# A change to a kernel

A Trainium2 kernel in raw Bass. Each change is traced through the code before it is run; then its result is given, and at the end why.

## The inputs

From the reference program:

~~~python
D_MODEL = 2048
BATCH = 1
SEQ = 128
DEPTH = 2
DEC_BATCH = 1
DEC_SEQ = 128
PAST_LEN = 128
GRID_W = 64
ROPE_THETA = 10000.0
Q_BLOCK = 128
EPS = 1e-6
HEAD_DIM = 128
N_EVEN = (DEPTH + 1) // 2
N_ODD = DEPTH // 2
DA_HEADS = 8
DA_SUB = HEAD_DIM // 2
GQ_HEADS = 8
GQ_KV_HEADS = 2
GQ_REP = GQ_HEADS // GQ_KV_HEADS
ML_HEADS = 8
ML_DK = 128
ML_DV = 128
ML_CHUNK = 64
ML_CONV = 3
MLA_HEADS = 8
MLA_Q_RANK = 512
MLA_KV_RANK = 256
MLA_NOPE = 128
MLA_ROPE = 64
MLA_V = 128
D_FF = 5632
FFN_CONV = 3
EVEN_WIDTHS = (DA_HEADS * HEAD_DIM, DA_HEADS * HEAD_DIM, DA_HEADS * HEAD_DIM,
               GQ_HEADS * HEAD_DIM, GQ_KV_HEADS * HEAD_DIM, GQ_KV_HEADS * HEAD_DIM)
ODD_WIDTHS = (ML_HEADS * ML_DK, ML_HEADS * ML_DK, ML_HEADS * ML_DV, ML_HEADS * ML_DV,
              4 * ML_HEADS, MLA_Q_RANK, MLA_KV_RANK, MLA_ROPE)
EVEN_IN = sum(EVEN_WIDTHS)
ODD_IN = sum(ODD_WIDTHS)
EVEN_MIX = DA_HEADS * HEAD_DIM + GQ_HEADS * HEAD_DIM
~~~

The reference program's inputs, by name, type and shape:

~~~text
x_prompt: float32 [1, 128, 2048]
x_sample: float32 [1, 128, 2048]
cache_da_k: float32 [1, 1, 8, 2, 128, 64]
cache_da_v: float32 [1, 1, 8, 128, 128]
cache_gq_k: float32 [1, 1, 2, 128, 128]
cache_gq_v: float32 [1, 1, 2, 128, 128]
cache_mla_ckv: float32 [1, 1, 128, 256]
cache_mla_kpe: float32 [1, 1, 128, 64]
state_ml_C: float32 [1, 1, 2, 8, 128, 128]
state_ml_n: float32 [1, 1, 2, 8, 128]
state_ml_m: float32 [1, 1, 2, 8]
c: float32 [1, 2048]
c_ctx: float32 [2048]
norm1_g: float32 [2, 2048]
norm2_g: float32 [2, 2048]
w_mod: float32 [2, 2048, 12288]
b_mod: float32 [2, 12288]
even_w_in: float32 [1, 2048, 4608]
even_w_out: float32 [1, 2048, 2048]
da_lambda: float32 [1, 4, 64]
da_subln_g: float32 [1, 128]
gq_q_norm_g: float32 [1, 128]
gq_k_norm_g: float32 [1, 128]
odd_w_in: float32 [1, 2048, 4960]
odd_w_out: float32 [1, 2048, 2048]
ml_conv_w: float32 [1, 3, 2048]
ml_conv_b: float32 [1, 2048]
ml_gate_b: float32 [1, 32]
ml_norm_g: float32 [1, 128]
mla_q_norm_g: float32 [1, 512]
mla_w_uq: float32 [1, 512, 1536]
mla_kv_norm_g: float32 [1, 256]
mla_w_ukv: float32 [1, 256, 2048]
ffn_w_up: float32 [2, 2048, 11264]
ffn_conv_w: float32 [2, 3, 11264]
ffn_conv_b: float32 [2, 11264]
ffn_w_down: float32 [2, 5632, 2048]
final_norm_g: float32 [2048]
~~~

## The kernel

This version passes the check below. Parts that the changes do not touch are left out, as marked.

~~~python
from contextlib import ExitStack
import concourse.bass as bass
import numpy as np
from concourse import mybir
F32 = mybir.dt.float32
F32R = mybir.dt.float32r
ALU = mybir.AluOpType
ACT = mybir.ActivationFunctionType
X_AXIS = mybir.AxisListType.X
P = 128
D = 2048
KD = D // P
T = 128
NT = 2 * T
DEPTH = 2
GRID_W = 64
EPS = 1e-6
HEADS = 8
KV_HEADS = 2
SUB = 64
Q_RANK, KV_RANK = 512, 256
NOPE = 128
D_FF = 5632
KF = D_FF // P
EVEN_TILES = 36
LAM_INIT = 0.8 - 0.6
MASKED = -1.0e30
RAW = 8
SPLIT = 4
CHUNKS = 2
SLABW = 512
GROUP = SLABW // P
# ... lines 33 to 39 stand in the diff
C_SEL = 1280
C_SUM = 1408
C_COLUMN = 1410
NCONST = 1441
QUAD = 32
# ... lines 45 to 83 left out
PCOL = {}
# ... lines 85 to 88 left out
NPAR = _at
# ... lines 90 to 127 left out
        self.sem, self.base = sem, 0
    def at(self, n):
        return self.base + n
    def advance(self, n):
        self.base += n
def wait(eng, sem, value):
    if not isinstance(value, int) or value > 0:
        eng.wait_ge(sem, value)
class Phase:
    def __init__(self, load, iters, groups, per_group, mods=0, iter0=0, by_halves=True):
        self.load, self.iters, self.groups, self.per_group, self.mods, self.iter0 = \
# ... lines 139 to 149 left out
        self.own_at = [s for s, slab in enumerate(self.seq) if slab[0] == "own"]
# ... lines 151 to 156 left out
        self.before = [("own", 0)] * RAW
# ... lines 158 to 166 left out
    def group(self, i, g):
        return self.group0 + i * self.groups + g
    def half(self, i, g):
        return self.half0 + i * self.groups + g
    def mod_group(self, i, j):
        return self.mod0 + i * self.mods + j
    def loads_of(self, slot):
        return (self.slabs - slot + RAW - 1) // RAW if self.slabs > slot else 0
    def first_bank(self, g):
        return 2 * ((self.group0 + g) % 2)
# ... lines 177 to 179 left out
    for n, ph in enumerate(phases):
        ph.own0, ph.group0, ph.mod0, ph.half0 = own, group, mod, half
        ph.slot0, ph.before = list(held), list(last)
# ... lines 183 to 192 left out
        ph.next = phases[n + 1] if n + 1 < len(phases) else None
# ... lines 194 to 203 left out
def over(ap, n):
    return ap.unsqueeze(len(ap.shape)).broadcast_to([*ap.shape, n])
def trunk(nc, ins, outs):
    ctx = ExitStack()
    with ctx:
        def sb(name, shape, dt=F32, scope=ctx):
            return scope.enter_context(nc.sbuf_tensor(name, shape, dt))
        def tally(name):
            return Tally(ctx.enter_context(nc.semaphore(name)))
        raw = sb("raw", [P, RAW, CHUNKS, SLABW])
# ... lines 214 to 216 left out
        const = sb("const", [P, NCONST])
        par = sb("par", [P, NPAR])
        mod = sb("mod", [P, DEPTH, 6 * KD, 2])
        norm_gain = sb("norm_gain", [P, DEPTH, 2, KD, 2])
# ... lines 221 to 226 stand in the diff
        ident = const[:, C_IDENT:C_IDENT + P]
        ones = const[:, C_ONES:C_ONES + P]
        landed = [tally(f"landed{s}") for s in range(RAW)]
        hi_done = tally("hi_done")
        lo_done = tally("lo_done")
        slab_used = tally("slab_used")
        mod_used = tally("mod_used")
        half_ready = tally("half_ready")
# ... lines 235 to 240 stand in the diff
        tap = [tally(f"tap{n}") for n in range(3)]
        silu_done = tally("silu_done")
        act_done = tally("act_done")
# ... lines 244 to 249 left out
        pool_step = tally("pool_step")
# ... lines 251 to 271 left out
        ph = {
            "mod": Phase(None, 4, 0, 0, mods=2),
            "even_in": Phase(plain(ins["even_w_in"], 0, 2), 4, 2, KS, mods=2),
            "even_in_end": Phase(plain(ins["even_w_in"], 8, 1), 1, 1, KS),
            ("out", 0): Phase(plain(ins["even_w_out"], 0, 2), 2, 2, KS, mods=2),
            ("up", 0): Phase(plain(ins["ffn_w_up0"], 0, 2), 2, 2, KS, mods=2),
# ... lines 278 to 323 left out
        def slab_landed(f, i, s):
            slot = s % RAW
            return landed[slot].sem, 16 * (f.slot0[slot] + i * f.loads_of(slot) + s // RAW + 1)
        def split_hi(act, f, i, o):
            q, s = f.own(i, o), f.own_at[o]
            act.wait_ge(*slab_landed(f, i, s))
            wait(act, slab_used.sem, q - SPLIT + 1)
            act.activation(w_hi[:, o % SPLIT], raw[:, s % RAW], ACT.Copy).then_inc(hi_done.sem, 1)
        def split_lo(dve, f, i, o):
            q, s = f.own(i, o), f.own_at[o]
            dve.wait_ge(hi_done.sem, q + 1)
# ... lines 335 to 347 stand in the diff
                    elif not last:
                        due = f, i + 1, ahead - owns
                    else:
                        due = f.next, 0, ahead - owns
                    if due[0] is not None:
                        split(eng, *due)
                        if also:
                            also(eng, *due)
            rolled(eng, f.iters, body)
            if not owns:
                for o in range(SPLIT):
                    split(eng, f.next, 0, o)
            return left_over(f, places)
# ... lines 361 to 364 left out
        def run_pieces(f, places, i, s, first, left=()):
# ... lines 366 to 377 left out
        def product_stream(pe, f, slab_products, left):
            places = placed(f, [], [None] * 3 + [lambda i, j: turn_mod(pe, f, i, j)])
            def body(i, first, last):
                for s, (kind, g, k) in enumerate(f.seq):
# ... lines 382 to 384 left out
                    else:
                        o = f.own_at.index(s)
                        pe.wait_ge(lo_done.sem, f.own(i, o) + 1)
                        if k == 0:
                            out = 2 * (f.group(i, g) - 1)
                            wait(pe, summed.sem, out - 1 if f.by_halves else out)
# ... lines 391 to 395 left out
                    run_pieces(f, places, i, s, first, left)
            rolled(pe, f.iters, body)
# ... lines 398 to 421 stand in the diff
            dve.wait_ge(rows_turned.sem, f.mod_group(i, j) + 1)
# ... lines 423 to 429 stand in the diff
        def tile_region(first_bank, t, rows=P):
            return banks[0:rows, first_bank + t // 2, NT * (t % 2):NT * (t % 2) + NT]
        def three_products(pe, made, hi, lo, x_hi, x_lo, start, stop, t):
# ... lines 433 to 436 left out
        def tile_products(pe, slot, first_bank, moving, start, stop, out):
            for t in range(GROUP):
                made = tile_region(first_bank, t)
# ... lines 440 to 453 left out
        with ExitStack() as scope:
# ... lines 455 to 457 left out
            first = ph[order[0]]
            with nc.Block() as block:
                @block.sync
                def _(sp):
                    sp.dma_start(par[:], ins["params"]).then_inc(small_in.sem, 16)
                    sp_first(sp, first)
                @block.gpsimd
# ... lines 465 to 470 stand in the diff
                    act.dma_start(lam_rows[:], ins["da_lambda"].rearrange("a b c -> a (b c)")
                                  .broadcast_to([P, 4 * SUB])).then_inc(lam_in.sem, 16)
# ... lines 473 to 482 left out
                def _(dve):
# ... lines 484 to 495 left out
                    dve.tensor_scalar(lam[:], lam[:], LAM_INIT, None, ALU.add).then_inc(dve_step.sem, 1)
# ... lines 497 to 499 left out
                    pe.wait_ge(act_step.sem, 1)
            small_in.advance(16)
# ... lines 502 to 563 stand in the diff
                    act.activation(xs[:, 4 * b:4 * b + 4, 0:NT], src[:, 4 * b:4 * b + 4], ACT.Copy).then_inc(A.sem, 1)
            def on_dve(dve):
                for b in range(4):
                    dve.wait_ge(A.sem, A.at(1 + b))
                    dve.tensor_tensor(xs[:, 4 * b:4 * b + 4, NT:2 * NT], src[:, 4 * b:4 * b + 4],
                                      xs[:, 4 * b:4 * b + 4, 0:NT].bitcast(F32), ALU.subtract).then_inc(V.sem, 1)
            return dict(act=on_act, dve=on_dve, steps=(4, 4, 0),
                        ready=lambda pe, k: pe.wait_ge(V.sem, V.at(1 + CHUNKS * k // 4)))
        def project(phases, operands, act_pieces, dve_pieces, moving=(None, None, None, None), products=None,
                    before=None):
# ... lines 574 to 590 left out
            with nc.Block() as block:
# ... lines 592 to 597 left out
                def _(act):
                    ahead("act", act)
                    left = []
                    for n, f in enumerate(phases):
# ... lines 602 to 608 stand in the diff
                def _(dve):
                    ahead("dve", dve)
                    left = []
                    for n, f in enumerate(phases):
# ... lines 613 to 619 stand in the diff
                def _(pe):
                    ahead("pe", pe)
                    left = []
                    for n, f in enumerate(phases):
                        own = products and products[n]
                        if own:
                            left = product_stream(pe, f, lambda i, s, g, k, f=f, own=own: own(pe, f, i, s, g, k), left)
                        else:
                            left = split_products(pe, f, operands[n], lambda i, o, f=f: ready(pe, f, i, o), left)
                    for _, call in left:
# ... lines 630 to 635 stand in the diff
            return banks[0:rows, f.first_bank(g) + n, :].rearrange("p (t n) -> p t n", t=2)
        def products_done(eng, f, i, g, n):
            if n == 0:
                eng.wait_ge(half_ready.sem, f.half(i, g) + 1)
            else:
                eng.wait_ge(slab_used.sem, group_used(f, i, g))
        def copy_out(dst, first=0):
            def piece(act, f, i, g):
                tile0 = first + GROUP * (i * f.groups + g)
                for n in range(2):
                    products_done(act, f, i, g, n)
# ... lines 647 to 668 stand in the diff
                for n in range(2):
                    products_done(act, f, i, g, n)
                    act.activation(u[:, 2 * n:2 * n + 2], half_made(f, g, n), ACT.Copy
                                   ).then_inc(summed.sem, 1)
            def middle(act, f, i, g):
                act.wait_ge(summed.sem, 2 * f.group(i, g) + 2)
                y_free(act, f, i, g)
                for t in range(GROUP):
                    mid = act.activation(y[:, g % 2, t], u[:, t], ACT.Identity, bias=bias(f, i, g, t),
                                         scale=weight(f, i, g, 1, t))
                mid.then_inc(tap[0].sem, 1)
            def neighbour(which):
                to, frm = ((1, 0), None, (0, 1))[which]
                before, after = (tap[0], tap[1]) if which == 0 else (tap[1], tap[2])
                def piece(dve, f, i, g):
                    dve.wait_ge(before.sem, before.at(count(f, i, g) + 1))
                    for t in range(GROUP):
                        yt = y[:, g % 2, t].rearrange("p (s n) -> p s n", s=2)[:, :, to:to + T - 1]
                        ut = u[:, t].rearrange("p (s n) -> p s n", s=2)[:, :, frm:frm + T - 1]
                        added = dve.scalar_tensor_tensor(yt, ut, weight(f, i, g, which, t), yt, ALU.mult, ALU.add)
# ... lines 689 to 702 stand in the diff
                bias_col = PCOL["ffn_conv_b"] + l * 2 * KF
                def column(base):
                    return lambda f, i, g, t: par[:, tiles_at(base + g * KF + t + GROUP * (i + f.iter0), 1)]
                def weight(f, i, g, which, t):
                    return column(conv_col + which * 2 * KF)(f, i, g, t)
                def y_free(act, f, i, g):
                    wait(act, act_done.sem, act_done.at(i + f.iter0))
                def silu(act, f, i, g):
                    if g == 0:
                        act.wait_ge(tap[2].sem, tap[2].at(f.group(i, g) - ups[0].group0 + 1))
                        act.activation(y[:, 0], y[:, 0], ACT.Silu).then_inc(silu_done.sem, 1)
                def multiply(dve, f, i, g):
                    if g == 1:
                        dve.wait_ge(tap[2].sem, tap[2].at(f.group(i, g) - ups[0].group0 + 1))
                        dve.wait_ge(silu_done.sem, silu_done.at(i + f.iter0 + 1))
                        dve.tensor_tensor(acts[:, tiles_at(GROUP * (i + f.iter0), GROUP), :], y[:, 0], y[:, 1], ALU.mult
                                          ).then_inc(act_done.sem, 1)
# ... lines 720 to 725 left out
                def moving_hi(act, f, i, s):
                    if s < f.per_group and isinstance(i, int) and i == 0:
                        act.wait_ge(act_done.sem, act_done.at(chunk0(s) // GROUP + 1))
                    act.activation(xs[:, slot_of(s), 0:NT], acts[:, chunk0(s):chunk0(s) + CHUNKS], ACT.Copy
                                   ).then_inc(mov_hi.sem, 1)
                def moving_lo(dve, f, i, s):
                    dve.wait_ge(mov_hi.sem, mov_hi.at(i * f.slabs + s + 1))
# ... lines 733 to 747 stand in the diff
                    t.advance(iters)
                mov_hi.advance(down.iters * down.slabs)
                mov_lo.advance(down.iters * down.slabs)
        def out_projection(l, mix):
            f = ph["out", l]
# ... lines 753 to 759 stand in the diff
            n = src.shape[1]
            flat = work.rearrange("p n t -> p (n t)")
            sq = flat[:, 0:n * NT].rearrange("p (n t) -> p n t", n=n)
            rows = P if together else n
# ... lines 764 to 969 left out
                            act.activation(w, w, ACT.Exp, scale=k["scale"]).then_inc(exped.sem, 1)
# ... lines 971 to 994 left out
        def even_layer(l):
            with ExitStack() as outer:
                mix = sb("mix0", [P, 2 * HEADS, NT], scope=outer)
                with ExitStack() as scope:
                    qkv = sb("qkv", [P, EVEN_TILES, NT], scope=scope)
                    kv_cache = sb("kv_cache", [P, 2, 10, P], scope=scope)
                    def load_cache(sp):
                        sp.dma_start(kv_cache[:, 0], ins["k_cache"]).then_inc(small_in.sem, 16)
# ... lines 1003 to 1015 stand in the diff
                        work = sb("work0", [P, 10, NT], scope=inner)
                        feature_rms(qkv[:, QB:KB + KV_HEADS], work,
                                    [(slice(0, HEADS), par[:, PCOL["gq_q_norm_g"]:PCOL["gq_q_norm_g"] + 1], 1.0),
# ... lines 1019 to 1072 left out
        VM, OM, QD, KV, PE_T = 0, 8, 16, 20, 22
        def mlstm(kq, prj, gates, mix):
            R = 2 * HEADS
            NEG_M, Z, A_, EM, WG = range(5)
            with ExitStack() as scope:
# ... lines 1078 to 1081 left out
                qa = sb("qa", [P, R, T], scope=scope)
# ... lines 1083 to 1088 left out
                with ExitStack() as inner:
                    gs, ex, lf, bs = (qa[0:R, a:b] for a, b in ((0, 4), (4, 6), (6, 8), (8, 10)))
# ... lines 1091 to 1097 stand in the diff
                    with nc.Block() as block:
                        @block.sync
                        def _(sp):
                            sp.dma_start(c0[:], ins["state"]).then_inc(small_in.sem, 16)
                            sp.wait_ge(V.sem, V.at(9))
                            sp.dma_start(outs["new_ml_m"], ms[0:HEADS, :, T - 1],
                                         allow_slow_non_contiguous=True).then_inc(stored.sem, 16)
# ... lines 1105 to 1111 stand in the diff
                            dve.tensor_scalar(gates[:], gates[:], gate_b[:], None, ALU.add).then_inc(V.sem, 1)
                            dve.tensor_scalar(kq[:, 0:HEADS], kq[:, 0:HEADS], P ** -0.5, None, ALU.mult)
                            dve.wait_ge(E.sem, E.at(1))
# ... lines 1115 to 1119 left out
                            dve.tensor_scalar(lf, f_rows, 0.0, None, ALU.min).then_inc(V.sem, 1)
                            dve.wait_ge(A.sem, A.at(2))
                            dve.wait_ge(V.sem, V.at(4))
                            dve.tensor_tensor(lf, lf, ex, ALU.subtract).then_inc(V.sem, 1)
# ... lines 1124 to 1130 stand in the diff
                            dve.wait_ge(V.sem, V.at(7))
                            for d in range(2):
                                sn = dve.tensor_tensor_scan(mm_[:, d], zz[:, d], zz[:, d], m0[:, d:d + 1],
                                                            ALU.max, ALU.max)
                            sn.then_inc(V.sem, 1)
                            dve.wait_ge(V.sem, V.at(8))
                            dve.tensor_tensor(ms[:], bs, mm_[:], ALU.add).then_inc(V.sem, 1)
# ... lines 1138 to 1341 left out
        def latent_attention(prj, mix):
            KEYS = 3 * T
            with ExitStack() as scope:
# ... lines 1345 to 1349 left out
                with ExitStack() as inner:
# ... lines 1351 to 1419 left out
                    def ukv_keys(act, f, i, g):
                        act.wait_ge(slab_used.sem, group_used(f, i, g))
                        act.activation(kn[:, 4 * g:4 * g + 4], banks[:, 0:4, 0:KEYS], ACT.Copy).then_inc(part_copied.sem, 2)
                    def ukv_values(dve, f, i, g):
                        dve.wait_ge(part_copied.sem, 2 * g + 2)
                        dve.tensor_copy(vt[:, :, 4 * g:4 * g + 4], banks[:, 4:7, :].rearrange("p t (h n) -> p t h n", h=4)
                                        ).then_inc(summed.sem, 2)
# ... lines 1427 to 1433 stand in the diff
                    def one(pe, h, out):
                        tok = slice(T * stream, T * stream + T)
# ... lines 1436 to 1445 left out
        def odd_layer(l):
            with ExitStack() as outer:
                mix = sb("mix1", [P, 2 * HEADS, NT], scope=outer)
                with ExitStack() as scope:
                    prj = sb("prj", [P, 23, NT], scope=scope)
                    gates = sb("gates", [4 * HEADS, NT], scope=scope)
                    with ExitStack() as rec:
# ... lines 1453 to 1460 stand in the diff
                            def column(base):
                                return lambda f, i, g, t: par[:, tiles_at(base + GROUP * (i * f.groups + g) + t, 1)]
# ... lines 1463 to 1466 left out
                            def y_free(act, f, i, g):
                                wait(act, silu_done.sem, silu_done.at(count(f, i, g) - 1))
# ... lines 1469 to 1483 left out
                            def tail_copy(act, f, i, g):
# ... lines 1485 to 1490 left out
                                else:
                                    act.activation(prj[:, QD + 3:QD + 5], half_made(f, g, 0), ACT.Copy)
                                    act.activation(prj[:, QD + 5], half_made(f, g, 1)[:, 0], ACT.Copy)
                                    act.activation(prj[0:SUB, PE_T], half_made(f, g, 1, SUB)[:, 1], ACT.Copy
                                                   ).then_inc(summed.sem, 2)
                            act_pieces, dve_pieces = convolution(u, y, weight, column(PCOL["ml_conv_b"]), count,
                                                                 y_free)
                            project([fq, ph["odd_vo"], ph["odd_tail"]],
                                    [lambda s, k: xs[:, CHUNKS * k:CHUNKS * k + CHUNKS]] * 3,
# ... lines 1500 to 1509 stand in the diff
            ffn(l)
# ... lines 1511 to 1556 stand in the diff
          "odd_w_out", "ml_conv_w", "ml_conv_b", "ml_gate_b", "ml_norm_g", "mla_q_norm_g", "mla_w_uq",
          "mla_kv_norm_g", "mla_w_ukv", "ffn_w_up", "ffn_conv_w", "ffn_conv_b", "ffn_w_down", "final_norm_g")
# ... lines 1559 to 1561 left out
def returned(r):
# ... lines 1563 to 1565 left out
    made = (y[0], y[1], da_k[None, None], r["new_da_v"].transpose(1, 0, 2)[None, None],
# ... lines 1567 to 1584 left out
~~~

## The check

Each version is built for the chip and then run in the instruction-level simulator with its race detector on. The run must end, and the outputs must be finite and agree with the reference within bounds. A version can fail by a data race, a semaphore race, a deadlock, NaN or inf, wrong values, a read of memory that it has not written, or a refusal by the build. The simulator fills memory that was never written with NaN and refuses most reads of bytes that still belong to an earlier tile.

## Change 1, to the kernel above

~~~diff
--- before.py
+++ after.py
@@ -33,7 +33,7 @@
 MOD_SLABS = KD // CHUNKS
 BATCH = 4
 MOD_GROUPS = 6 * D // SLABW
-MOD_ROWS, MOD_COLS = 4, 6
+MOD_BANK, SPREAD_BANK, SUM_BANK = 4, 6, 7
 C_IDENT, C_ONES, C_ROT_SUB, C_ROT_HD = 0, 128, 256, 384
 C_COS_SUB, C_SIN_SUB, C_COS_HD, C_SIN_HD = 512, 640, 768, 896
 C_MASK = 1024
@@ -221,6 +221,9 @@
         cond = sb("cond", [P, KD, QUAD])
         mod_rows = sb("mod_rows", [P, 2, SLABW])
         lam = sb("lam", [P, 1])
+        sums = sb("sums", [P, NT])
+        rt = sb("rt", [P, 2])
+        spare = sb("spare", [P, 1])
         gate_b = sb("gate_b", [4 * HEADS, 1])
         m0 = sb("m0", [2 * HEADS, 2])
         banks = ctx.enter_context(nc.psum_tensor("banks", [P, 8, 512], F32))
@@ -235,6 +238,18 @@
         part_copied = tally("part_copied")
         summed = tally("summed")
         resid = tally("resid")
+        squared = tally("squared")
+        paired = tally("paired")
+        folded = tally("folded")
+        norm_summed = tally("norm_summed")
+        norm_mean = tally("norm_mean")
+        norm_root = tally("norm_root")
+        norm_inv = tally("norm_inv")
+        norm_spread = tally("norm_spread")
+        normed = tally("normed")
+        modulated = tally("modulated")
+        xs_hi = tally("xs_hi")
+        xs_lo = tally("xs_lo")
         rows_out = tally("rows_out")
         rows_turned = tally("rows_turned")
         mod_done = tally("mod_done")
@@ -335,13 +350,15 @@
             wait(dve, slab_used.sem, q - SPLIT + 1)
             dve.tensor_tensor(w_lo[:, o % SPLIT], raw[:, s % RAW], w_hi[:, o % SPLIT].bitcast(F32),
                               ALU.subtract).then_inc(lo_done.sem, 1)
-        def split_stream(eng, f, split, places, also=None, left=()):
+        def split_stream(eng, f, split, places, also=None, left=(), beside=None):
             owns = len(f.own_at)
             def body(i, first, last):
                 for s, (kind, g, k) in enumerate(f.seq):
                     run_pieces(f, places, i, s, first, left)
                     if kind == "mod":
                         continue
+                    if beside and first:
+                        beside(eng, f.own_at.index(s))
                     ahead = f.own_at.index(s) + SPLIT
                     if ahead < owns:
                         due = f, i, ahead
@@ -398,24 +415,23 @@
             return left_over(f, places)
         def mod_products(pe, f, i, s, j, k):
             if k == 0:
-                wait(pe, rows_out.sem, f.mod_group(i, j) - 1)
+                wait(pe, mod_done.sem, f.mod_group(i, j) - 1)
             for c in range(CHUNKS):
                 n = CHUNKS * k + c
                 quad = QUAD * (n % QUADS)
-                mm = pe.matmul(banks[quad:quad + QUAD, MOD_ROWS + j % 2, :], cond[:, n, :], raw[:, s % RAW, c, :],
+                mm = pe.matmul(banks[quad:quad + QUAD, MOD_BANK + j % 2, :], cond[:, n, :], raw[:, s % RAW, c, :],
                                start=n < QUADS, stop=n >= KD - QUADS)
             return mm
         def copy_mod_rows(act, f, i, j):
             n = f.mod_group(i, j)
             act.wait_ge(mod_used.sem, f.mod_slab(i, MOD_SLABS * j + MOD_SLABS - 1) + 1)
             wait(act, rows_turned.sem, n - 1)
-            act.activation(mod_rows[:, j % 2, :], banks[:, MOD_ROWS + j % 2, :], ACT.Copy).then_inc(rows_out.sem, 1)
+            act.activation(mod_rows[:, j % 2, :], banks[:, MOD_BANK + j % 2, :], ACT.Copy).then_inc(rows_out.sem, 1)
         def turn_mod(pe, f, i, j):
             n = f.mod_group(i, j)
             pe.wait_ge(rows_out.sem, n + 1)
-            wait(pe, mod_done.sem, n - 1)
             for t in range(GROUP):
-                mm = pe.matmul(banks[:, MOD_COLS + j % 2, 2 * t:2 * t + 2], mod_rows[:, j % 2, P * t:P * t + P],
+                mm = pe.matmul(banks[:, MOD_BANK + j % 2, 2 * t:2 * t + 2], mod_rows[:, j % 2, P * t:P * t + P],
                                const[:, C_SUM:C_SUM + 2], start=True, stop=True)
             mm.then_inc(rows_turned.sem, 1)
         def add_mod_bias(dve, f, i, j):
@@ -423,7 +439,7 @@
             l, tile = mod_columns(f, i, j)
             bias = par[:, PCOL["b_mod"] + l * 6 * KD:PCOL["b_mod"] + (l + 1) * 6 * KD]
             dve.tensor_tensor(mod[:, l, tiles_at(tile, GROUP), :],
-                              banks[:, MOD_COLS + j % 2, 0:2 * GROUP].rearrange("p (t s) -> p t s", s=2),
+                              banks[:, MOD_BANK + j % 2, 0:2 * GROUP].rearrange("p (t s) -> p t s", s=2),
                               over(bias[:, tiles_at(tile, GROUP)], 2), ALU.add).then_inc(mod_done.sem, 1)
         def tiles_at(n, k):
             return slice(n, n + k) if isinstance(n, int) else bass.ds(n, k)
@@ -465,6 +481,7 @@
                 def _(pool):
                     pool.wait_ge(state_in.sem, 32)
                     pool.wait_ge(tokens_in.sem, 32)
+                    pool.memset(spare[:], 0.0).then_inc(resid.sem, 8)
                 @block.scalar
                 def _(act):
                     act.dma_start(const[:], ins["constants"]).then_inc(tokens_in.sem, 16)
@@ -502,62 +519,85 @@
             act_step.advance(2)
             dve_step.advance(5)
         A, V, E = act_step, dve_step, pe_step
-        def norm_before(l, n, xs, h, r, sums):
+        PARTS, LEAD = KD // CHUNKS, 3
+        def inverse_norm():
+            def on_pe(pe):
+                pe.wait_ge(folded.sem, folded.at(8))
+                for st in range(2):
+                    mm = pe.matmul(banks[:, SUM_BANK, 2 * st:2 * st + 2], sums[:, T * st:T * st + T],
+                                   const[:, C_ONES:C_ONES + 2], start=True, stop=True)
+                mm.then_inc(norm_summed.sem, 1)
+                pe.wait_ge(norm_inv.sem, norm_inv.at(1))
+                for st in range(2):
+                    mm = pe.matmul(banks[:, SPREAD_BANK, T * st:T * st + T], over(rt[:, st], P), ident,
+                                   start=True, stop=True)
+                mm.then_inc(norm_spread.sem, 1)
+            def on_act(act):
+                act.wait_ge(norm_mean.sem, norm_mean.at(1))
+                act.activation(rt[:], rt[:], ACT.Sqrt).then_inc(norm_root.sem, 1)
+            def on_dve(dve):
+                dve.wait_ge(norm_summed.sem, norm_summed.at(1))
+                dve.tensor_scalar(rt[:].unsqueeze(2), banks[:, SUM_BANK, 0:4].rearrange("p (s n) -> p s n", s=2)[:, :, 0:1],
+                                  1.0 / D, EPS, ALU.mult, ALU.add).then_inc(norm_mean.sem, 1)
+                dve.wait_ge(norm_root.sem, norm_root.at(1))
+                dve.reciprocal(rt[:], rt[:]).then_inc(norm_inv.sem, 1)
+                dve.wait_ge(norm_spread.sem, norm_spread.at(1))
+            return on_pe, on_act, on_dve
+        def norm_over():
+            for t in (norm_summed, norm_mean, norm_root, norm_inv, norm_spread):
+                t.advance(1)
+            for t, n in ((resid, 8), (squared, 8), (paired, 7), (folded, 8)):
+                t.advance(n)
+        def norm_before(l, n, xs, h):
             gains, gain = norm_gain[:, l, n], par[:, PCOL[f"norm{n + 1}_g"] + l * KD:PCOL[f"norm{n + 1}_g"] + (l + 1) * KD]
             shifts, scales = mod[:, l, 3 * n * KD:(3 * n + 1) * KD, :], mod[:, l, (3 * n + 1) * KD:(3 * n + 2) * KD, :]
-            PARTS = ((0, 2), (2, 4), (4, 8), (8, 12), (12, 16))
-            MULTIPLIED, MODULATED, SPLIT_UP = (7, 9, 12, 15, 18), (8, 10, 13, 16, 19), (11, 14, 17, 20, 21)
-            def four(buf, b):
-                return buf[:, 4 * b:4 * b + 4]
-            def part(buf, b):
-                return buf[:, PARTS[b][0]:PARTS[b][1]]
-            def four_sum(b):
-                return sums[:, b]
+            sum_pe, sum_act, sum_dve = inverse_norm()
+            def tiles(b):
+                return slice(CHUNKS * b, CHUNKS * b + CHUNKS)
+            def modulate(act, b):
+                act.wait_ge(normed.sem, normed.at(b + 1))
+                for k in range(CHUNKS * b, CHUNKS * b + CHUNKS):
+                    for st in range(2):
+                        tile = h[:, k, T * st:T * st + T]
+                        made = act.activation(tile, tile, ACT.Identity, bias=shifts[:, k, st:st + 1],
+                                              scale=gains[:, k, st:st + 1])
+                made.then_inc(modulated.sem, 1)
+                act.wait_ge(modulated.sem, modulated.at(b + 1))
+                act.activation(xs[:, tiles(b), 0:NT], h[:, tiles(b)], ACT.Copy).then_inc(xs_hi.sem, 1)
+            def multiply(dve, b):
+                dve.tensor_tensor(h[:, tiles(b)], x[:, tiles(b)],
+                                  banks[:, SPREAD_BANK, 0:NT].unsqueeze(1).broadcast_to([P, CHUNKS, NT]), ALU.mult
+                                  ).then_inc(normed.sem, 1)
+            def low(dve, b):
+                dve.wait_ge(xs_hi.sem, xs_hi.at(b + 1))
+                dve.tensor_tensor(xs[:, tiles(b), NT:2 * NT], h[:, tiles(b)], xs[:, tiles(b), 0:NT].bitcast(F32),
+                                  ALU.subtract).then_inc(xs_lo.sem, 1)
             def on_act(act):
-                for b in range(4):
-                    act.activation(four(h, b), four(x, b), ACT.Square).then_inc(A.sem, 1)
-                act.wait_ge(V.sem, V.at(5))
-                act.activation(r[:], r[:], ACT.Sqrt).then_inc(A.sem, 1)
-                for b in range(len(PARTS)):
-                    act.wait_ge(V.sem, V.at(MODULATED[b]))
-                    act.activation(part(xs, b)[:, :, 0:NT], part(h, b), ACT.Copy).then_inc(A.sem, 1)
-            def on_pe(pe):
-                for b in range(4):
-                    pe.wait_ge(V.sem, V.at(1 + b))
-                    mm = pe.matmul(banks[:, 0, 0:NT], ones, four_sum(b), start=b == 0, stop=b == 3)
-                mm.then_inc(E.sem, 1)
+                sum_act(act)
+                for b in range(LEAD):
+                    modulate(act, b)
             def on_dve(dve):
-                for b in range(4):
-                    dve.wait_ge(A.sem, A.at(1 + b))
-                    dve.tensor_reduce(four_sum(b), four(h, b).rearrange("p k t -> p t k"), X_AXIS, ALU.add
-                                      ).then_inc(V.sem, 1)
                 dve.scalar_tensor_tensor(gains, scales, 1.0, over(gain, 2), ALU.add, ALU.mult)
-                dve.wait_ge(E.sem, E.at(1))
-                dve.tensor_scalar(r[:], banks[:, 0, 0:NT], 1.0 / D, EPS, ALU.mult, ALU.add).then_inc(V.sem, 1)
-                dve.wait_ge(A.sem, A.at(5))
-                dve.reciprocal(r[:], r[:]).then_inc(V.sem, 1)
-                dve.wait_ge(V.sem, V.at(6))
-                def low(b):
-                    dve.wait_ge(A.sem, A.at(6 + b))
-                    dve.tensor_tensor(part(xs, b)[:, :, NT:2 * NT], part(h, b), part(xs, b)[:, :, 0:NT].bitcast(F32),
-                                      ALU.subtract).then_inc(V.sem, 1)
-                for b, (k0, k1) in enumerate(PARTS):
-                    dve.tensor_tensor(part(h, b), part(x, b), r[:].unsqueeze(1).broadcast_to([P, k1 - k0, NT]), ALU.mult
-                                      ).then_inc(V.sem, 1)
-                    dve.wait_ge(V.sem, V.at(MULTIPLIED[b]))
-                    for k in range(k0, k1):
-                        for st in range(2):
-                            tile = h[:, k, T * st:T * st + T]
-                            ts = dve.tensor_scalar(tile, tile, gains[:, k, st:st + 1], shifts[:, k, st:st + 1],
-                                                   ALU.mult, ALU.add)
-                    ts.then_inc(V.sem, 1)
+                sum_dve(dve)
+                for b in range(LEAD):
+                    multiply(dve, b)
                     if b:
-                        low(b - 1)
-                low(len(PARTS) - 1)
+                        low(dve, b - 1)
+            def act_at(act, o):
+                if o + LEAD < PARTS:
+                    modulate(act, o + LEAD)
+            def dve_at(dve, o):
+                if o + LEAD < PARTS:
+                    multiply(dve, o + LEAD)
+                if o + LEAD <= PARTS:
+                    low(dve, o + LEAD - 1)
             def ready(pe, k):
-                b = max(n for n, (k0, _) in enumerate(PARTS) if k0 <= CHUNKS * k)
-                pe.wait_ge(V.sem, V.at(SPLIT_UP[b]))
-            return dict(act=on_act, pe=on_pe, dve=on_dve, steps=(10, 21, 1), ready=ready)
+                pe.wait_ge(xs_lo.sem, xs_lo.at(k + 1))
+            def over_():
+                norm_over()
+                for t in (normed, modulated, xs_hi, xs_lo):
+                    t.advance(PARTS)
+            return dict(act=on_act, pe=sum_pe, dve=on_dve, act_at=act_at, dve_at=dve_at, ready=ready, over=over_)
         def split_before(src, xs):
             def on_act(act):
                 for b in range(4):
@@ -602,7 +642,7 @@
                         left = split_stream(act, f, split_hi, placed(f, bound(act, f, act_pieces[n]),
                                                               bound(act, f, [copy_mod_rows])),
                                             also=also(moving[1]),
-                                            left=left)
+                                            left=left, beside=None if n else before.get("act_at"))
                     for _, call in left:
                         call()
                 @block.vector
@@ -613,7 +653,7 @@
                         left = split_stream(dve, f, split_lo, placed(f, bound(dve, f, dve_pieces[n]),
                                                               bound(dve, f, [None] * 5 + [add_mod_bias])),
                                             also=also(moving[2]),
-                                            left=left)
+                                            left=left, beside=None if n else before.get("dve_at"))
                     for _, call in left:
                         call()
                 @block.tensor
@@ -630,6 +670,8 @@
                         call()
             for counted, n in zip((A, V, E), before.get("steps", (0, 0, 0))):
                 counted.advance(n)
+            if "over" in before:
+                before["over"]()
         def group_used(f, i, g):
             return f.own(i, f.per_group * (g + 1) - 1) + 1
         def half_made(f, g, n, rows=P):
@@ -647,22 +689,46 @@
                     act.activation(dst[:, tiles_at(tile0 + 2 * n, 2), :], half_made(f, g, n), ACT.Copy
                                    ).then_inc(summed.sem, 1)
             return piece
-        def residual_pieces(tb, gate):
-            def multiply(dve, f, i, g):
-                wait(dve, resid.sem, f.group(i, g) - resid_skip[0])
-                tile0 = GROUP * (i * f.groups + g)
+        def square_half(act, sq, q, n):
+            act.wait_ge(resid.sem, resid.at(2 * q + n + 1))
+            if q:
+                act.wait_ge(folded.sem, folded.at(2 * q + n - 1))
+            act.activation(sq[:, 2 * n:2 * n + 2], x[:, GROUP * q + 2 * n:GROUP * q + 2 * n + 2], ACT.Square
+                           ).then_inc(squared.sem, 1)
+        def fold_half(dve, sq, q, n):
+            dve.wait_ge(squared.sem, squared.at(2 * q + n + 1))
+            a, b = sq[:, 2 * n], sq[:, 2 * n + 1]
+            if q == 0 and n == 0:
+                dve.tensor_tensor(sums[:], a, b, ALU.add).then_inc(folded.sem, 1)
+                return
+            dve.tensor_tensor(a, a, b, ALU.add).then_inc(paired.sem, 1)
+            dve.wait_ge(paired.sem, paired.at(2 * q + n))
+            dve.wait_ge(folded.sem, folded.at(2 * q + n))
+            dve.tensor_tensor(sums[:], sums[:], a, ALU.add).then_inc(folded.sem, 1)
+        def residual_pieces(tb, sq, gate):
+            def add_half(dve, f, i, g, n):
+                q = i * f.groups + g
+                products_done(dve, f, i, g, n)
+                if q:
+                    dve.wait_ge(resid.sem, resid.at(2 * q + n - 1))
+                tiles = slice(GROUP * q + 2 * n, GROUP * q + 2 * n + 2)
+                two = tb[:, 2 * n:2 * n + 2].rearrange("p t (s n) -> p t s n", s=2)
+                made = banks[:, f.first_bank(g) + n, :].rearrange("p (t s n) -> p t s n", t=2, s=2)
+                dve.tensor_tensor(two, made, over(gate[:, tiles, :], T), ALU.mult).then_inc(summed.sem, 1)
+                dve.wait_ge(summed.sem, 2 * f.group(i, g) + n + 1)
+                dve.tensor_tensor(x[:, tiles], x[:, tiles], tb[:, 2 * n:2 * n + 2], ALU.add).then_inc(resid.sem, 1)
+            def add(dve, f, i, g):
                 for n in range(2):
-                    products_done(dve, f, i, g, n)
-                    two = tb[:, 2 * n:2 * n + 2].rearrange("p t (s n) -> p t s n", s=2)
-                    made = banks[:, f.first_bank(g) + n, :].rearrange("p (t s n) -> p t s n", t=2, s=2)
-                    dve.tensor_tensor(two, made, over(gate[:, tiles_at(tile0 + 2 * n, 2), :], T), ALU.mult
-                                      ).then_inc(summed.sem, 1)
-            def update(dve, f, i, g):
-                dve.wait_ge(summed.sem, 2 * f.group(i, g) + 2)
-                xt = x[:, tiles_at(GROUP * (i * f.groups + g), GROUP), :]
-                dve.tensor_tensor(xt, xt, tb[:], ALU.add).then_inc(resid.sem, 1)
-            return [], [multiply, update]
-        resid_skip = [0]
+                    add_half(dve, f, i, g, n)
+            def fold(dve, f, i, g):
+                for n in range(2):
+                    fold_half(dve, sq, i * f.groups + g, n)
+            def square(act, f, i, g):
+                if i == 0 and g == 0:
+                    act.activation(spare[:], const[:, C_ONES:C_ONES + 1], ACT.Sqrt)
+                for n in range(2):
+                    square_half(act, sq, i * f.groups + g, n)
+            return [square], [add, fold]
         def convolution(u, y, weight, bias, count, y_free):
             def take(act, f, i, g):
                 wait(act, tap[2].sem, tap[2].at(count(f, i, g)))
@@ -689,14 +755,24 @@
                     added.then_inc(after.sem, 1)
                 return piece
             return [take, None, middle], [None, None, None, neighbour(0), None, neighbour(2)]
-        project([ph["mod"]], [None], [[]], [[]])
+        with ExitStack() as scope:
+            sq = sb("sq", [P, GROUP, NT], scope=scope)
+            def first_squares(act):
+                for q in range(KD // GROUP):
+                    for n in range(2):
+                        square_half(act, sq, q, n)
+            def first_folds(dve):
+                for q in range(KD // GROUP):
+                    for n in range(2):
+                        fold_half(dve, sq, q, n)
+            project([ph["mod"]], [None], [[]], [[]], before=dict(act=first_squares, dve=first_folds))
         def ffn(l):
             ups, down = [ph[k, l] for k in ("up", "up_end") if (k, l) in ph], ph["down", l]
             with ExitStack() as scope:
                 acts = sb(f"acts{l}", [P, KF, NT], scope=scope)
                 xs = sb(f"xs_ffn{l}", [P, KD, 2 * NT], F32R, scope)
-                r = sb(f"r_ffn{l}", [P, NT], scope=scope)
                 tb = sb(f"tb{l}", [P, GROUP, NT], scope=scope)
+                sq = sb(f"sq{l}", [P, GROUP, NT], scope=scope)
                 u = sb(f"u{l}", [P, GROUP, NT], scope=scope)
                 y = sb(f"y{l}", [P, 2, GROUP, NT], scope=scope)
                 conv_col = PCOL["ffn_conv_w"] + l * 3 * 2 * KF
@@ -733,15 +809,14 @@
                     dve.tensor_tensor(xs[:, slot_of(s), NT:2 * NT], acts[:, chunk0(s):chunk0(s) + CHUNKS],
                                       xs[:, slot_of(s), 0:NT].bitcast(F32), ALU.subtract).then_inc(mov_lo.sem, 1)
                 iters = sum(f.iters for f in ups)
-                resid_skip[0] += 2 * iters
-                act_resid, dve_resid = residual_pieces(tb, mod[:, l, 5 * KD:6 * KD, :])
+                act_resid, dve_resid = residual_pieces(tb, sq, mod[:, l, 5 * KD:6 * KD, :])
                 project([*ups, down], [lambda s, k: xs[:, CHUNKS * k:CHUNKS * k + CHUNKS]] * len(ups)
                         + [lambda s, k: xs[:, slot_of(s)]],
                         [[*act_pieces, None, None, None, silu]] * len(ups) + [act_resid],
                         [[*dve_pieces, multiply]] * len(ups) + [dve_resid],
                         moving=(down, moving_hi, moving_lo,
                                 lambda pe, f, i, s: pe.wait_ge(mov_lo.sem, mov_lo.at(i * f.slabs + s + 1))),
-                        before=norm_before(l, 1, xs, acts[:, 0:KD], r, tb))
+                        before=norm_before(l, 1, xs, acts[:, 0:KD]))
                 for t in tap:
                     t.advance(2 * iters)
                 for t in (silu_done, act_done):
@@ -753,7 +828,8 @@
             with ExitStack() as scope:
                 xs = sb(f"xs_out{l}", [P, KD, 2 * NT], F32R, scope)
                 tb = sb(f"tb_out{l}", [P, GROUP, NT], scope=scope)
-                act_pieces, dve_pieces = residual_pieces(tb, mod[:, l, 2 * KD:3 * KD, :])
+                sq = sb(f"sq_out{l}", [P, GROUP, NT], scope=scope)
+                act_pieces, dve_pieces = residual_pieces(tb, sq, mod[:, l, 2 * KD:3 * KD, :])
                 project([f], [lambda s, k: xs[:, CHUNKS * k:CHUNKS * k + CHUNKS]], [act_pieces], [dve_pieces],
                         before=split_before(mix, xs))
         def feature_rms(src, work, gains, together=False, loads=None):
@@ -1003,13 +1079,10 @@
                         sp.dma_start(kv_cache[:, 1], ins["v_cache"]).then_inc(small_in.sem, 16)
                     with ExitStack() as inner:
                         xs = sb("xs_even", [P, KD, 2 * NT], F32R, inner)
-                        r = sb("r_even", [P, NT], scope=inner)
-                        tb = sb("tb_even", [P, GROUP, NT], scope=inner)
                         a, b = ph["even_in"], ph["even_in_end"]
                         project([a, b], [lambda s, k: xs[:, CHUNKS * k:CHUNKS * k + CHUNKS]] * 2,
                                 [[copy_out(qkv)], [copy_out(qkv, GROUP * a.iters * a.groups)]], [[], []],
-                                before=dict(norm_before(l, 0, xs, qkv[:, 0:KD], r, tb), sp=load_cache))
-                        resid_skip[0] += EVEN_TILES // GROUP
+                                before=dict(norm_before(l, 0, xs, qkv[:, 0:KD]), sp=load_cache))
                     QA, KA, VA, QB, KB, VB = 0, 8, 16, 24, 32, 34
                     turned = sb("turned0", [P, 20, P], scope=scope)
                     with ExitStack() as inner:
@@ -1091,7 +1164,7 @@
                     zz = sb("zz", [R, 2, T], scope=inner)
                     mm_ = sb("mm", [R, 2, T], scope=inner)
                     ms = sb("ms", [R, 2, T], scope=inner)
-                    zero = sb("zero", [R, T], scope=inner)
+                    zero = qa[0:R, 10]
                     n_end = sb("n_end", [R, 2], scope=inner)
                     f_rows = gs.rearrange("r (d k) t -> r d k t", k=2)[:, :, 1]
                     i_rows = gs.rearrange("r (d k) t -> r d k t", k=2)[:, :, 0]
@@ -1105,7 +1178,7 @@
                             sp.wait_ge(stored.sem, stored.at(16))
                         @block.gpsimd
                         def _(pool):
-                            pool.memset(zero[:], 0.0).then_inc(pool_step.sem, 1)
+                            pool.memset(zero, 0.0).then_inc(pool_step.sem, 1)
                             pool.memset(va[:, :, P:P + 1], 1.0)
                         @block.vector
                         def _(dve):
@@ -1124,7 +1197,7 @@
                             dve.wait_ge(V.sem, V.at(5))
                             dve.wait_ge(pool_step.sem, pool_step.at(1))
                             for d in range(2):
-                                sn = dve.tensor_tensor_scan(bs[:, d], lf[:, d], zero[:], 0.0, ALU.add, ALU.add)
+                                sn = dve.tensor_tensor_scan(bs[:, d], lf[:, d], zero, 0.0, ALU.add, ALU.add)
                             sn.then_inc(V.sem, 1)
                             dve.wait_ge(V.sem, V.at(6))
                             dve.tensor_tensor(zz[:], i_rows, bs, ALU.subtract).then_inc(V.sem, 1)
@@ -1427,7 +1500,6 @@
                     project([ph["uq"], ph["ukv"]], [None] * 2, [[uq_copy], [ukv_keys]], [[], [ukv_values]],
                             products=[uq_products, ukv_products],
                             before=dict(sp=lambda sp: sp.wait_ge(stored.sem, stored.at(0))))
-                    resid_skip[0] += 6
                     rotate(qp[:, :, T:NT], C_ROT_SUB, C_COS_SUB, C_SIN_SUB, work)
                 def score(stream):
                     cols = slice(0, T) if stream == 0 else slice(T, KEYS)
@@ -1453,8 +1525,6 @@
                         kq = sb("kq", [P, 2 * HEADS, NT], scope=rec)
                         with ExitStack() as inner:
                             xs = sb("xs_odd", [P, KD, 2 * NT], F32R, inner)
-                            r = sb("r_odd", [P, NT], scope=inner)
-                            tb = sb("tb_odd", [P, GROUP, NT], scope=inner)
                             u = sb("u_odd", [P, GROUP, NT], scope=inner)
                             y = sb("y_odd", [P, 2, GROUP, NT], scope=inner)
                             fq = ph["odd_qk"]
@@ -1500,10 +1570,9 @@
                                     [[*act_pieces, None, None, None, silu], [copy_out(prj)], [tail_copy]],
                                     [dve_pieces, [], []],
                                     products=[None, None, tail_products],
-                                    before=norm_before(l, 0, xs, prj[:, 0:KD], r, tb))
+                                    before=norm_before(l, 0, xs, prj[:, 0:KD]))
                             for t in (*tap, silu_done):
                                 t.advance(4)
-                            resid_skip[0] += 10
                         mlstm(kq, prj, gates, mix)
                     latent_attention(prj, mix)
                 out_projection(l, mix)
@@ -1511,46 +1580,30 @@
         even_layer(0)
         odd_layer(1)
         with ExitStack() as scope:
-            sq = sb("sq", [P, KD, NT], scope=scope)
-            sums = sb("sums_end", [P, 4, NT], scope=scope)
-            r = sb("r_end", [P, NT], scope=scope)
             y_out = sb("y_out", [P, KD, NT], scope=scope)
             g0 = PCOL["final_norm_g"]
+            sum_pe, sum_act, sum_dve = inverse_norm()
             with nc.Block() as block:
                 @block.sync
                 def _(sp):
                     for b in range(4):
-                        sp.wait_ge(V.sem, V.at(7 + b))
+                        sp.wait_ge(V.sem, V.at(1 + b))
                         sp.dma_start(outs["y"][:, 4 * b:4 * b + 4], y_out[:, 4 * b:4 * b + 4]).then_inc(stored.sem, 16)
                     sp.wait_ge(stored.sem, stored.at(64))
                 @block.scalar
                 def _(act):
-                    for b in range(4):
-                        act.activation(sq[:, 4 * b:4 * b + 4], x[:, 4 * b:4 * b + 4], ACT.Square).then_inc(A.sem, 1)
-                    act.wait_ge(V.sem, V.at(5))
-                    act.activation(r[:], r[:], ACT.Sqrt).then_inc(A.sem, 1)
+                    sum_act(act)
                 @block.vector
                 def _(dve):
-                    for b in range(4):
-                        dve.wait_ge(A.sem, A.at(1 + b))
-                        dve.tensor_reduce(sums[:, b], sq[:, 4 * b:4 * b + 4].rearrange("p k t -> p t k"), X_AXIS, ALU.add
-                                          ).then_inc(V.sem, 1)
-                    dve.wait_ge(E.sem, E.at(1))
-                    dve.tensor_scalar(r[:], banks[:, 0, 0:NT], 1.0 / D, EPS, ALU.mult, ALU.add).then_inc(V.sem, 1)
-                    dve.wait_ge(A.sem, A.at(5))
-                    dve.reciprocal(r[:], r[:]).then_inc(V.sem, 1)
-                    dve.wait_ge(V.sem, V.at(6))
-                    for b in range(4):
-                        for k in range(4 * b, 4 * b + 4):
-                            st = dve.scalar_tensor_tensor(y_out[:, k], x[:, k], par[:, g0 + k:g0 + k + 1], r[:],
-                                                          ALU.mult, ALU.mult)
-                        st.then_inc(V.sem, 1)
+                    sum_dve(dve)
+                    for k in range(KD):
+                        st = dve.scalar_tensor_tensor(y_out[:, k], x[:, k], par[:, g0 + k:g0 + k + 1],
+                                                      banks[:, SPREAD_BANK, 0:NT], ALU.mult, ALU.mult)
+                        if k % 4 == 3:
+                            st.then_inc(V.sem, 1)
                 @block.tensor
                 def _(pe):
-                    for b in range(4):
-                        pe.wait_ge(V.sem, V.at(1 + b))
-                        mm = pe.matmul(banks[:, 0, 0:NT], ones, sums[:, b], start=b == 0, stop=b == 3)
-                    mm.then_inc(E.sem, 1)
+                    sum_pe(pe)
 INPUTS = ("x_prompt", "x_sample", "cache_da_k", "cache_da_v", "cache_gq_k", "cache_gq_v", "cache_mla_ckv",
           "cache_mla_kpe", "state_ml_C", "state_ml_n", "state_ml_m", "c", "c_ctx", "norm1_g", "norm2_g", "w_mod",
           "b_mod", "even_w_in", "even_w_out", "da_lambda", "da_subln_g", "gq_q_norm_g", "gq_k_norm_g", "odd_w_in",
~~~

### Trace

1. Hunks, in order.
 - Constants: `MOD_ROWS, MOD_COLS = 4, 6` become `MOD_BANK, SPREAD_BANK, SUM_BANK = 4, 6, 7`.
 - New SBUF: `sums` [P,256], `rt` [P,2], `spare` [P,1]. New tallies: `squared`, `paired`, `folded`, `norm_*`, `normed`, `modulated`, `xs_hi`, `xs_lo`.
 - `split_stream`: hook `beside` on own slabs of the first iteration.
 - Mod pieces: rows and columns share bank 4+j%2; the `mod_done` wait moves from `turn_mod` to `mod_products`.
 - Start block: Pool memsets `spare` and increments `resid` by 8.
 - `inverse_norm`, `norm_over`, `norm_before`: rewritten, with sums taken earlier.
 - `project`: passes `act_at`/`dve_at`, and calls `before["over"]()` at its end.
 - `residual_pieces`: adds by halves, then squares (ACT) and folds (DVE) into `sums`.
 - Mod project: first squares and folds. `ffn`, `out_projection`: buffer `sq`. Even, odd, latent: `r`, `tb`, `resid_skip` removed.
 - `mlstm`: `zero` becomes `qa[0:R, 10]`. Final norm: uses `inverse_norm`.

2. Mod banks. Can matmuls of group n overwrite columns of group n-2 in the same bank? `wait(pe, mod_done.sem, f.mod_group(i, j) - 1)` needs n-1 counts, which covers group n-2. `turn_mod` writes the bank only after `rows_out` reaches n+1, so the copy has read the rows. In phase "mod", j=0 fills slabs 0 to 7 and turns about slab 10; j=1 turns about slab 2 of the next trip, ahead of its bank's reuse at slab 8. No cycle appears.

3. First squares. `resid` holds 8 after the Pool memset, base 0, so `resid.at(1)`..`at(8)` pass. ACT half index m=2q+n waits `folded` >= m-1 for q>0; DVE folds m after `squared` >= m+1. Index 0 writes `sums`; index 1 pairs, waits `paired` >= 1 and `folded` >= 1. Index 7 ends with folded 8, paired 7, squared 8. These match `norm_over`'s 8, 8, 7, 8.

4. Inverse norm. `sums` slices as the stationary operand against two columns of ones give token sums in bank 7, columns 0 to 3. `over(rt[:, st], P)` against `ident` gives rt[n] on every partition in bank 6. Each handoff has its own semaphore. The mod groups use banks 4 and 5, so bank 6 survives while DVE multiplies from it.

5. Staggered norm in the even layer. The lead handles parts 0 to 2. At own slab o DVE does multiply(o+3) and low(o+2); ACT does modulate(o+3). PE at k waits `xs_lo` >= k+1, supplied by low(k) at slab k-2, ahead of any split that needs slab k used. At o=5 low(7) runs and the stream ends. Can `copy_out(qkv)` overwrite `h`, which is `qkv[:, 0:KD]`, too soon? The first copy waits `half_ready` for group 0, and PE reached k=7 only after `xs_lo` 8, so every read of `h` is over. The overlap is ordered.

6. Bases. `over_` runs after the Block of `project`: `if "over" in before: before["over"]()` stands beside the `counted.advance` loop, after the last engine body. After the even projection the bases are resid 8, squared 8, paired 7, folded 8.

7. Out projection of layer 0 runs with those bases. Half 0 raises `resid` to 9 and the square waits `resid.at(1)` = 9, which is real. Its end values are resid 16, squared 16, paired 14, folded 16. `split_before` carries no `over`, so the bases stay 8, 8, 7, 8.

8. `ffn(0)`. Its norm waits `folded.at(8)` = 16, correct. The same `project` holds `down` with `act_resid, dve_resid`. Are the tallies advanced before those pieces are emitted? `norm_over` is called only from `over_`, and `over_` runs after that project's Block. No other printed line advances `resid` or `squared` in between. The `down` pieces are therefore emitted with resid base 8 while the semaphore is already 16.

9. First `down` half, q=0, n=0. ACT: `act.wait_ge(resid.sem, resid.at(2 * q + n + 1))` waits for 9, and the value is 16, so it passes at once. ACT then runs Square on `x[:, 0:2]`. DVE: `products_done`, multiply into `tb`, then `x[:, tiles]` is written, raising resid to 17. ACT's square has no `products_done` of its own. Does another wait order it? The surrounding `split_hi` waits concern `landed` and `slab_used`, which PE raises after `lo_done`; DVE's add for this half comes after `half_ready` of the group, which PE raises in its last slab of it, so those waits lie before the add. ACT's read and DVE's write of `x` are unordered.

10. The last half, 2q+n=7: `resid.at(8)` = 16 also passes with no add of `down` done. All eight halves are thus exposed. The fold waits `squared.at(1)` = 9 to `at(8)` = 16 against a value of 16, so these waits do not order DVE's read of `sq` after ACT's write. `paired.at` (at most 14, value 14) and `folded.at` are stale in the same way, so DVE's read of `a` right after writing it is unguarded too; the Trainium skill's Vector engine page says that the pipeline drain does not make a same-engine read-after-write safe.

11. Do the counts hang later? After `ffn(0)` the bases become 16, 16, 14, 16 and the values are 24, 24, 21, 24; the odd norm's `folded.at(8)` = 24 is met. Nothing blocks. The fault is confined to unguarded accesses in both `down` phases.

12. Remaining places. `zero` takes row 10 of `qa`, outside the slices 0 to 10 of `gs`, `ex`, `lf`, `bs`. It is memset by Pool under `pool_step` before the scan. The final norm reads bank 6 after `norm_spread`. In `down`, integer `q` in `slice` needs an unrolled trip; the lines of `rolled` and of that phase are left out, so nothing is concluded.

13. Weighing. The stale bases of step 8 hold on every schedule, and the layer-0 `down` phase is the first place they bite. Stale squares would also give wrong values, but the race detector meets the unordered `x` and `sq` accesses earlier. The waits are met by old increments of the same chain rather than by rival increments, so a data race is the better label than a semaphore race. The forecast is a data race.

Verdict before the run: it fails with a data race (chance of passing: 4 in 100).

### Result

The version failed with a data race.

~~~text
RaceCondition: Single-core race (core 0)
WRITE(x) without proper synchronization with prior op READ(x) which is Activation instruction #678, but this WRITE is only synchronized with Activation instructions through #676.
Prior Instruction I-7258 : ACT Activation wait:S[resid]>=9 out=[dt.float32@sq0_set:[[1024, 128], [1, 512]]] in=[dt.float32@x_set:[[4096, 128], [1, 512]], 0, 1, 0] func=ActivationFunctionType.Square  update:S[squared]++1
Current Instruction I-8285 : DVE TensorTensor wait:S[summed]>=71 out=[dt.float32@x_set:[[4096, 128], [1, 512]]] in=[dt.float32@x_set:[[4096, 128], [1, 512]], dt.float32@tb0_set:[[1024, 128], [1, 512]]] op=AluOpType.add  update:S[resid]++1
~~~

## Trying a fix

Steps 8 and 9 already found it. The ACT Square that waits `S[resid]>=9` is the first `down` half in `ffn(0)`; the DVE add behind `S[summed]>=71` writes `x` beside it. The wait needs 17: `norm_over` runs only after that project, so these pieces must count one norm further.

~~~diff
--- before.py
+++ after.py
@@ -690,12 +690,12 @@
                                    ).then_inc(summed.sem, 1)
             return piece
-        def square_half(act, sq, q, n):
-            act.wait_ge(resid.sem, resid.at(2 * q + n + 1))
+        def square_half(act, sq, q, n, run=0):
+            act.wait_ge(resid.sem, resid.at(8 * run + 2 * q + n + 1))
             if q:
-                act.wait_ge(folded.sem, folded.at(2 * q + n - 1))
+                act.wait_ge(folded.sem, folded.at(8 * run + 2 * q + n - 1))
             act.activation(sq[:, 2 * n:2 * n + 2], x[:, GROUP * q + 2 * n:GROUP * q + 2 * n + 2], ACT.Square
                            ).then_inc(squared.sem, 1)
-        def fold_half(dve, sq, q, n):
-            dve.wait_ge(squared.sem, squared.at(2 * q + n + 1))
+        def fold_half(dve, sq, q, n, run=0):
+            dve.wait_ge(squared.sem, squared.at(8 * run + 2 * q + n + 1))
             a, b = sq[:, 2 * n], sq[:, 2 * n + 1]
             if q == 0 and n == 0:
@@ -703,13 +703,13 @@
                 return
             dve.tensor_tensor(a, a, b, ALU.add).then_inc(paired.sem, 1)
-            dve.wait_ge(paired.sem, paired.at(2 * q + n))
-            dve.wait_ge(folded.sem, folded.at(2 * q + n))
+            dve.wait_ge(paired.sem, paired.at(7 * run + 2 * q + n))
+            dve.wait_ge(folded.sem, folded.at(8 * run + 2 * q + n))
             dve.tensor_tensor(sums[:], sums[:], a, ALU.add).then_inc(folded.sem, 1)
-        def residual_pieces(tb, sq, gate):
+        def residual_pieces(tb, sq, gate, run=0):
             def add_half(dve, f, i, g, n):
                 q = i * f.groups + g
                 products_done(dve, f, i, g, n)
                 if q:
-                    dve.wait_ge(resid.sem, resid.at(2 * q + n - 1))
+                    dve.wait_ge(resid.sem, resid.at(8 * run + 2 * q + n - 1))
                 tiles = slice(GROUP * q + 2 * n, GROUP * q + 2 * n + 2)
                 two = tb[:, 2 * n:2 * n + 2].rearrange("p t (s n) -> p t s n", s=2)
@@ -723,10 +723,10 @@
             def fold(dve, f, i, g):
                 for n in range(2):
-                    fold_half(dve, sq, i * f.groups + g, n)
+                    fold_half(dve, sq, i * f.groups + g, n, run)
             def square(act, f, i, g):
                 if i == 0 and g == 0:
                     act.activation(spare[:], const[:, C_ONES:C_ONES + 1], ACT.Sqrt)
                 for n in range(2):
-                    square_half(act, sq, i * f.groups + g, n)
+                    square_half(act, sq, i * f.groups + g, n, run)
             return [square], [add, fold]
         def convolution(u, y, weight, bias, count, y_free):
@@ -810,5 +810,5 @@
                                       xs[:, slot_of(s), 0:NT].bitcast(F32), ALU.subtract).then_inc(mov_lo.sem, 1)
                 iters = sum(f.iters for f in ups)
-                act_resid, dve_resid = residual_pieces(tb, sq, mod[:, l, 5 * KD:6 * KD, :])
+                act_resid, dve_resid = residual_pieces(tb, sq, mod[:, l, 5 * KD:6 * KD, :], 1)
                 project([*ups, down], [lambda s, k: xs[:, CHUNKS * k:CHUNKS * k + CHUNKS]] * len(ups)
                         + [lambda s, k: xs[:, slot_of(s)]],
~~~

With `run` at 1 the `down` halves wait for `resid`, `squared` and `folded` from 17 to 24 and `paired` from 15 to 21, all raised by `down` itself. The first squares and the out projection keep `run` 0, and `norm_over` still closes each norm of `norm_before` once. A new deadlock is unlikely, since ACT and DVE pieces have the order that the out projection already ran with. A second fault in the odd layer, `mlstm` or the final norm could still show. Chance of passing: 82 in 100.

The patched version passed the check.

The pass shows that offsets of 8 for `resid`, `squared` and `folded` and of 7 for `paired` are enough for the `down` pieces; it does not test each of them alone, and the patched version was not run on a chip. The patch cures the fault and keeps the early squares. One bound in the forecast is off: in `ffn(0)` the `down` pieces wait for `folded` only from 17 to 23, since `fold_half` asks at most `8 * run + 2 * q + n`. The literals 8 and 7 now stand in `norm_over` and in the halves, and must stay equal.

## Why change 1 failed

A wait for at least a count orders an access only if increments made before the wait's own producer cannot already meet it. That follows from how a semaphore counts. Before the change the squares stood in the Block that uses the norm, which comes after the Block with the residual adds, so they needed no count of `resid`.

The Trainium skill's architecture page calls unsynced concurrent access to the same memory a real hazard, so the values could be wrong on a chip as well (not run).

The trace in hindsight. The forecast was right. Step 8 decided it: `over_` runs after the Block that holds the `down` pieces. Step 9 named the reported pair. The recounts hold: 16 against 9 to 16 for `resid` and `squared`, 14 for `paired`, and 24 in step 11. Step 2's slab positions and step 5's `half_ready` timing rest on left-out lines. The stale `squared`, `paired` and `folded` waits of step 10 are not in the message, and the patched version removes them too. Its pass also settles, in the simulator, the shared mod banks and the row 10 `zero`.

To carry over. When waits count from a base that a helper advances, compare base and semaphore value at the point where each piece is emitted, above all where one block both consumes an old round and produces the next.
